# A change to a kernel

A Trainium2 kernel in raw Bass. Each change is traced through the code before it is run; then its result is given, and at the end why.

## The inputs

From the reference program:

~~~python
D_MODEL = 1024
BATCH = 1
SEQ = 512
DEPTH = 1
CTX_LEN = 256
GRID_W = 64
D_MIX = D_MODEL
RW_WIDTH = D_MIX // 2
RW_HEAD = 64
RW_HEADS = RW_WIDTH // RW_HEAD
DECAY_LORA = 64
AAA_LORA = 64
MLA_WIDTH = D_MIX - RW_WIDTH
MLA_HEADS = 8
QK_NOPE = 64
QK_ROPE = 32
QK_DIM = QK_NOPE + QK_ROPE
V_HEAD = MLA_WIDTH // MLA_HEADS
Q_LORA = 384
KV_LORA = 256
AXIS_DIM = QK_ROPE // 2
ROPE_THETA = 10000.0
Q_BLOCK = 128
NORM_EPS = 1e-6
LNX_EPS = 64e-5
ATTN_SCALE = QK_DIM ** -0.5
N_SHIFT = 3 * RW_WIDTH + 2 * DECAY_LORA + 2 * AAA_LORA
MLA_LAT = Q_LORA + KV_LORA + QK_ROPE
D_IN = N_SHIFT + RW_WIDTH + MLA_LAT + MLA_WIDTH
SPLITS = (N_SHIFT, N_SHIFT + RW_WIDTH, N_SHIFT + RW_WIDTH + MLA_LAT)
DEPTH_2 = 4
N_MIXERS = 3
HEAD_DIM = 64
MIX_WIDTH = D_MODEL
A_HEADS = 16
A_KV_HEADS = 4
A_GROUP = A_HEADS // A_KV_HEADS
A_IN = A_HEADS * HEAD_DIM + 2 * A_KV_HEADS * HEAD_DIM + MIX_WIDTH
B_HEADS = MIX_WIDTH // HEAD_DIM
WIN_H = 8
WIN_W = 16
C_HEADS = MIX_WIDTH // (2 * HEAD_DIM)
def setup_inputs(seed=0):
    out = dict(first_inputs(seed))
    for name, value in second_inputs(seed + 1).items():
        if name != "x":
            out[name + "_2"] = value
    return out
def setup_inputs(seed=0):
    import zlib
    import numpy as np
    out = dict(_drawn_inputs(seed))
    spreads = {}
    factors = {'ada_b': 3.98,
     'norm_g': 3.642,
     'rw_w2': 8.0,
     'rw_a0': 8.0,
     'rw_kk': 7.687,
     'rw_ka': 8.0,
     'rw_lnx_g': 8.0,
     'rw_lnx_b': 8.0,
     'mla_q_norm_g': 8.0,
     'mla_kv_norm_g': 8.0,
     'mla_w_uq': 4.961,
     'norm_g_2': 8.0,
     'ada_b_2': 7.901,
     'a_q_g_2': 8.0,
     'a_k_g_2': 8.0,
     'b_q_g_2': 8.0,
     'b_k_g_2': 8.0,
     'b_rpb_2': 8.0,
     'c_q_g_2': 8.0,
     'c_k_g_2': 8.0,
     'c_lam_q1_2': 64.0,
     'c_lam_k1_2': 64.0,
     'c_lam_q2_2': 7.788,
     'c_lam_k2_2': 22.007,
     'c_subln_g_2': 8.0}
    for name, (base, spread) in spreads.items():
        noise = np.random.default_rng([zlib.crc32(name.encode()), seed]).standard_normal(out[name].shape)
        drawn = base * np.exp(spread * noise) if base else spread * noise
        out[name] = jnp.asarray(drawn.astype(out[name].dtype))
    for name, factor in factors.items():
        out[name] = (out[name] * factor).astype(out[name].dtype)
    return out
~~~

## The kernel

This version passes the check below. Parts that the changes do not touch are left out, as marked.

~~~python
import math
from dataclasses import dataclass
from contextlib import ExitStack, contextmanager
import numpy as np
import concourse.bass as bass
from concourse import mybir
F32 = mybir.dt.float32
ALU = mybir.AluOpType
ACT = mybir.ActivationFunctionType
AX = mybir.AxisListType.X
P = 128
D = 1024
KT = D // P
SEQ, CTX = 512, 256
XT, CT = SEQ // P, CTX // P
NT = XT + CT
TOK = SEQ + CTX
# ... lines 18 to 23 left out
CH = 64
# ... lines 25 to 28 left out
Q_LORA, KV_LORA, QK_ROPE, QK_NOPE = 384, 256, 32, 64
# ... lines 30 to 46 left out
MASKS = ["up", "low", "up_i", "low_i"] + [f"up{m}" for m in LEVELS] + [f"low{m}" for m in LEVELS] + ["eye"]
# ... lines 48 to 74 left out
    both = np.stack([c, s]).reshape(2, NT, P, 4 * n)
# ... lines 76 to 89 left out
QCOLS, KCOLS, SPAN = 16, 32, 48
# ... lines 91 to 95 left out
        self.sem, self.base, self.count = sem, 0, 0
    def tick(self, n=1):
        self.count += n
        return self.sem, n
    def now(self):
        return self.sem, self.count
    def at(self, n):
        return self.sem, self.base + n
# ... lines 104 to 109 left out
        self.through = []
# ... lines 111 to 128 left out
        src, rows, width = self.chunks[self.sent]
        for semaphore, count in self.through[self.sent - self.SLOTS]:
            sync.wait_ge(semaphore, count)
        dst = self.slots[self.sent % self.SLOTS][:, 0:rows * width].rearrange("p (k n) -> p k n", k=rows)
        sync.dma_start(dst, src).then_inc(self.loaded[self.sent % self.SLOTS].sem, 16)
        self.sent += 1
    def get(self, eng, again=None):
        n = self.next if again is None else again
        if again is None:
            self.next += 1
        _, rows, width = self.chunks[n]
        eng.wait_ge(self.loaded[n % self.SLOTS].sem, 16 * (n // self.SLOTS + 1))
        return self.slots[n % self.SLOTS][:, 0:rows * width].rearrange("p (k n) -> p k n", k=rows)
    def release(self, *uses):
        self.through.append(uses)
class Program:
# ... lines 145 to 148 left out
        self.psum = self.stack.enter_context(nc.psum_tensor("psum", [P, 8 * 512], F32))
        self.stages = 0
    def keep(self, name, shape):
        return self.stack.enter_context(self.nc.sbuf_tensor(name, shape, F32))
    def counter(self, name):
        if name not in self.counters:
            self.counters[name] = Counter(self.stack.enter_context(self.nc.semaphore(name)))
        return self.counters[name]
    def bank(self, i, n=1):
        return self.psum[:, 512 * i:512 * (i + n)]
# ... lines 159 to 233 left out
    last = {}
# ... lines 235 to 243 left out
        last[v] = done
# ... lines 245 to 251 left out
def mod_operands(pr, dve, silu_w, pick, block, step, chunks=1):
# ... lines 253 to 258 left out
def mod_row_sums(pe, ps, silu_w, w, c=0, chunks=1):
    at = 2 * (chunks - 1 - c)
    for h in range(2):
        for j in range(4):
            k = 4 * h + j
            last = pe.matmul(ps[32 * j:32 * j + 32, :], silu_w[:, k, at:at + 32], w[:, k, :],
                             start=(h == 0), stop=(h == 1))
    return last
# ... lines 267 to 269 left out
        last = pe.matmul(ps[:, n * f:n * f + n], rows[:, P * f:P * f + P], pick[:, :], start=True, stop=True)
# ... lines 271 to 276 left out
def begin_stage(pr, out_t, bias_col, g_col):
    multiplied, copied, turned, operands = (pr.counter(s) for s in (
        "mod_multiplied", "mod_copied", "mod_turned", "mod_operands"))
    squared, rooted, scaled, flipped, moved_a, moved_v, chained, modulated = (pr.counter(n) for n in (
        "norm_squared", "norm_rooted", "norm_scaled", "norm_turned", "norm_moved_a", "norm_moved_v", "norm_chained",
        "norm_modulated"))
    with pr.stage() as (block, local):
        silu_w, pick = local("silu_wide", [P, KT, 32]), local("pick_rows", [P, 2])
# ... lines 285 to 433 left out
def layer_in_stage(pr, layer, kind, ctx_out, q_t, k_t, v_s, z_s, follow=None):
# ... lines 435 to 442 left out
    units = []
# ... lines 444 to 468 left out
    with pr.stage() as (block, local):
# ... lines 470 to 473 left out
        at = 2 * WCOLS + (2 * NT * 64 if rope else 2 * 64)
# ... lines 475 to 522 left out
        entry = Entry(scores=wait_scores,
                      second_place=lambda pe: pe.wait_ge(*z_read.at(n_z - 2)),
# ... lines 525 to 532 left out
        parts = follow(local, entry) if follow else None
# ... lines 534 to 605 left out
        def _(act):
            zs = 0
            def move(j):
# ... lines 609 to 615 left out
                src = pr.bank(j % 2)[:, :].rearrange("p (b t) -> p b t", b=4)
                if kind == "B" and ck == "k" and t < XT:
                    dst = k_t[:, 4 * part:4 * part + 4, 0:SEQ].rearrange("p b (r c) -> p b r c", c=GRID)
                    dst = dst[:, :, :, QCOLS * t:QCOLS * t + QCOLS]
                    src = src.rearrange("p b (r c) -> p b r c", c=QCOLS)
# ... lines 621 to 674 left out
        def _(pool):
# ... lines 676 to 737 left out
            for g in range(len(pairs) + 1):
                both = [i for i in (2 * g - 2, 2 * g - 1) if i in turn_no]
# ... lines 740 to 761 left out
        def _(dve):
            steps = 0
            zs = 0
# ... lines 765 to 929 left out
def bring_back(pr, sync):
    src = pr.x_aside.ap().rearrange("p (t n) -> p t n", t=NT)
    sync.dma_start(pr.X[:, :, :], src).then_inc(*pr.counter("x_back").tick(16))
def pair_units(pairs):
    units, groups = [], []
    for pair in pairs:
        tiles, group = pair["tiles"], len(groups)
# ... lines 937 to 942 left out
        groups.append(dict(dst=pair["dst"], last=len(units) - 1, z=[t["z"] for t in tiles]))
    return units, groups
def pair_attention(pr, local, pairs, next_mod, spare=None, entry=None):
    (scored, maxed, exped, filled, taken_a, taken_v, summed, scaled, mixed, finished, operands) = (
        pr.counter(s) for s in (
            "at_scored", "at_maxed", "at_exped", "at_turned", "at_moved_a", "at_moved_v", "at_chained", "at_weighted",
            "at_mixed", "at_stored", "mod_operands"))
    gate_out, columns_out = pr.counter("sub_gated"), pr.counter("mod_copied")
    rows_done, rows_taken, columns_done = pr.counter("mod_multiplied"), pr.counter("mod_taken"), pr.counter("mod_turned")
    gates_turned = pr.counter("gates_turned")
    units, groups = pair_units(pairs)
    n, n_pairs = len(units), len(units) // 2
    by_rows = units[0]["rows"] == 64
    SIDE, OUT = pr.bank(6), pr.bank(7)
    rows_at = {(2 * c + 2 if n_pairs > 12 else c): c for c in range(6 if next_mod else 0)}
    columns_at = max(rows_at, default=-2) + 1
    gates_at = {g["last"] // 2: x for x, g in enumerate(groups)}
    if spare is None:
        prob = local("prob", [P, 2, 2, TOK])
        prob_t = entry.free[:, 0:24 * P].rearrange("p (x q) -> p x q", x=24)
    else:
        flat = pr.h_t[:, :, :].rearrange("p k t -> p (k t)")
        prob = flat[:, 0:4 * TOK].rearrange("p (u m k) -> p u m k", u=2, m=2)
        prob_t = spare[:, 0:24 * P].rearrange("p (x q) -> p x q", x=24)
    gate_t = local("gate_t", [P, SEQ])
# ... lines 968 to 970 left out
    if next_mod:
        mod_rows = local("mod_rows", [P, WCOLS])
        silu_w, pick = local("silu_wide", [P, KT, 42]), local("pick_rows", [P, 12])
# ... lines 974 to 983 left out
    def blocks_of(i):
        if joined(i):
            return [(m, CTX * t + P * kt) for m in range(2) for kt in range(2) for t in range(2)]
        kts = range(units[i]["keys"] // P)
# ... lines 988 to 997 left out
        return sum(steps(x) for x in range(p))
# ... lines 999 to 1001 left out
    def tensor(pe, part):
        def wait_taken(p, e):
            pe.wait_ge(*taken_a.at(steps_before(p) + e + 1))
            pe.wait_ge(*taken_v.at(steps_before(p) + e + 1))
# ... lines 1006 to 1061 left out
        def side_free(p):
            before = [c for at, c in rows_at.items() if at < p]
# ... lines 1064 to 1067 left out
        def turn_pair(p):
            a, b = 2 * p, 2 * p + 1
            blocks = [prob[:, i % 2, m, at:at + P] for i in (a, b) for m, at in blocks_of(i)]
            zs = groups[gates_at[p]]["z"] if p in gates_at else []
# ... lines 1072 to 1077 left out
            low = [turn_bank(0, x // 8)[:, 64 * (x % 8):64 * (x % 8) + 64] for x in range(len(blocks))]
            high = [turn_bank(1, x // 8)[:, 64 * (x % 8):64 * (x % 8) + 64] for x in range(len(blocks))]
# ... lines 1080 to 1096 left out
        def do_mix(i):
# ... lines 1098 to 1107 left out
                        last = pe.matmul(OUT[64 * m:64 * m + 64, unit["at"]:unit["at"] + CTX], unit["tiles"][0]["v"][m][kt],
                                         prob_t[:, x:x + 2, :].rearrange("p x q -> p (x q)"), start=(kt == 0), stop=(kt == 1))
                last.then_inc(*mixed.tick())
                return
            kts = unit["keys"] // P
# ... lines 1113 to 1121 left out
        def sum_rows(p):
            w = pr.weights.get(pe)
            if rows_at[p] == 0:
                pe.wait_ge(*operands.at(2))
            side_free(p)
            wait_gates_out(p)
            mod_row_sums(pe, SIDE, silu_w, w, rows_at[p], 6).then_inc(*rows_done.tick())
# ... lines 1129 to 1136 left out
        if entry:
            entry.second_place(pe)
            pe.wait_ge(*exped.at(2))
# ... lines 1140 to 1154 left out
    def scalar(act, part):
        def do_exp(i, m):
            act.wait_ge(*maxed.at(2 * i + 2 - m))
            if i >= 2:
                act.wait_ge(*filled.at(steps_before(i // 2 - 1) + steps(i // 2 - 1) - (0 if i % 2 else 1)))
            if joined(i):
# ... lines 1161 to 1164 left out
                last.then_inc(*exped.tick())
                return
            keys = units[i]["keys"]
            act.activation(prob[:, i % 2, m, 0:keys], score_at(i, m), ACT.Exp, bias=neg_max[:, i % 4, m:m + 1],
                           accum_out=total[:, i % 4, m:m + 1]).then_inc(*exped.tick())
        def take_step(p, e):
            act.wait_ge(*filled.at(steps_before(p) + e + 1))
            if p:
                act.wait_ge(*mixed.at(2 * p))
            dst, src = step_out(0, e)
            act.activation(dst, src, ACT.Copy).then_inc(*taken_a.tick())
        def take_gate(group):
            if group:
                act.wait_ge(*finished.at(group))
            act.wait_ge(*gates_turned.at(group + 1))
# ... lines 1180 to 1204 left out
    def vector(dve, part, beside_second=None):
        def do_max(i, m):
            dve.wait_ge(*scored.at(2 * i + 2 - m))
            if joined(i):
                dve.tensor_reduce(neg_max[:, i % 4, 2 * m:2 * m + 2],
                                  score_at(i, m).rearrange("p (t k) -> p t k", t=2), AX, ALU.max, negate=True)\
                    .then_inc(*maxed.tick())
                return
            if i % 2:
                dve.wait_ge(*exped.at(2 * i - m))
            dve.tensor_reduce(neg_max[:, i % 4, m:m + 1], score_at(i, m), AX, ALU.max, negate=True)\
                .then_inc(*maxed.tick())
        def do_inverse(i):
            dve.wait_ge(*exped.at(2 * i + 2))
            if i >= 4:
                dve.wait_ge(*scaled.at(i - 3))
            sums = slice(0, 4 if joined(i) else 2)
            dve.reciprocal(inv[:, i % 4, sums], total[:, i % 4, sums]).then_inc(*summed.tick())
        def take_step(p, e):
            dve.wait_ge(*filled.at(steps_before(p) + e + 1))
            if p:
                dve.wait_ge(*mixed.at(2 * p))
            dst, src = step_out(1, e)
            dve.tensor_copy(dst, src).then_inc(*taken_v.tick())
        def finish(group):
            dve.wait_ge(*mixed.at(groups[group]["last"] + 1))
            dve.wait_ge(*gate_out.at(group + 1))
            dst = groups[group]["dst"]
            out, gate = OUT, gate_t[:, :]
            if units[groups[group]["last"]]["joined"]:
                out, gate = (x.rearrange("p (j q) -> p j q", j=2) for x in (out, gate))
            dve.tensor_tensor(dst, out, gate, ALU.mult).then_inc(*finished.tick())
# ... lines 1237 to 1242 left out
        for p in range(n_pairs):
            if p - 1 in gates_at:
                finish(gates_at[p - 1])
            if p:
                do_inverse(2 * p)
            take_step(p, 0)
            if p:
                do_inverse(2 * p + 1)
# ... lines 1251 to 1256 left out
            if p == 0:
                if beside_second:
                    beside_second()
                if next_mod:
                    mod_operands(pr, dve, silu_w, pick, 1, operands, 6)
                do_inverse(0)
                do_inverse(1)
            if p in rows_at:
                c = rows_at[p]
                dve.wait_ge(*rows_done.at(c + 1))
                mod_take(dve, mod_rows[:, :], SIDE, c, rows_taken.at(max(c, 1))).then_inc(*rows_taken.tick())
        finish(len(groups) - 1)
    def gpsimd(pool):
        if entry:
            entry.gates(pool)
        for i in range(n):
            pool.wait_ge(*summed.at(i + 1))
            if joined(i):
# ... lines 1275 to 1278 left out
                last.then_inc(*scaled.tick())
                continue
            z = units[i]["z"].rearrange("p (m f) -> p m f", m=2)
            pool.tensor_tensor(z, z, wide(inv[:, i % 4, 0:2], 2, 64), ALU.mult).then_inc(*scaled.tick())
    def sync(sp, part):
        if part != "rest":
            return
        if spare is None:
# ... lines 1287 to 1293 left out
        parts = pair_attention(pr, local, pairs, next_mod, spare)
# ... lines 1295 to 1312 left out
def window_pairs(q_t, k_t, v_s, v_mixed, z_s):
    pairs = []
    for j in range(8):
        rows = [slice(64 * m, 64 * m + 64) for m in range(2)]
        head = [slice(64 * (2 * j + m), 64 * (2 * j + m + 1)) for m in range(2)]
        tiles = [dict(window=None, keys=CTX, q=[q_t[s, j, P * t:P * t + P] for s in rows],
# ... lines 1319 to 1322 left out
    for j in range(8):
# ... lines 1324 to 1326 left out
        for t in range(XT):
# ... lines 1328 to 1332 left out
                         for x in range(2)] for g in grid]
            else:
                near = [[g[:, :, QCOLS * x:QCOLS * x + QCOLS] for x in range(2)] for g in grid]
            ks = [near[m] + [k_t[rows[m], j, SEQ:TOK]] for m in range(2)]
            v_near, x = {0: (v_s, 0), 1: (v_mixed, 0), 2: (v_mixed, 1), 3: (v_s, 2)}[t]
            vs = [[v_near[:, x, h], v_near[:, x + 1, h], v_s[:, XT, h], v_s[:, XT + 1, h]] for h in head]
            tiles.append(dict(window=WINDOW_KIND[t], keys=2 * CTX, q=qs, k=ks, v=vs, z=z_s[:, t, P * j:P * j + P]))
        dst = q_t[:, j, 0:SEQ].rearrange("p (r t c) -> p t r c", t=XT, c=QCOLS)
        pairs.append(dict(pair=j, tiles=tiles, dst=dst,
# ... lines 1342 to 1356 stand in the diff
        for col, tile in enumerate(pair["tiles"]):
            units.append(dict(group=len(groups), pair=pair["pair"], col=col, last=col == len(pair["tiles"]) - 1, **tile))
        groups.append(dict(dst=pair["dst"], shape=pair["shape"], last=len(units) - 1, z=[t["z"] for t in pair["tiles"]]))
# ... lines 1360 to 1377 stand in the diff
    def biased_by(i):
        return 2 * sum(u["window"] is not None for u in units[:i + 1])
    def table_of(i):
        return 3 * units[i]["pair"] + units[i]["window"]
    spare_users = sorted(at for what, at in fills.items() if what[0] == "gate" or what == "mod_cols")
    def before(at):
        return emptied.at(max((x for x in spare_users if x < at), default=0))
    final_unit = {table_of(i): i for i in range(first_x, n)}
    prob, prob2 = local("prob", [P, 3, 2 * CTX]), entry.free[:, 0:4 * CTX].rearrange("p (u k) -> p u k", u=2)
    gate_t = entry.late[0][:, 0:SEQ]
    raw = entry.late[1][:, 0:16 * SPAN].rearrange("p (m r c) -> p m r c", m=2, r=8)
    window = local("window", [P, 3 * KCOLS + 2])
    neg_max = local("neg_max", [P, 4, 2])
    total = local("total", [P, 4, 2])
    inv = local("inv_total", [P, 4, 2])
    mod_rows = entry.late[0][:, WCOLS:2 * WCOLS]
    silu_w, pick = local("silu_wide", [P, KT, 42]), local("pick_rows", [P, 12])
    def table(x):
        return entry.last[x % 4 // 2][:, 512 * (x % 2):512 * (x % 2) + 512].rearrange("p (m k) -> p m k", m=2)
    def score(i, m):
# ... lines 1398 to 1433 stand in the diff
            if i == first_x:
# ... lines 1435 to 1508 stand in the diff
                act.wait_ge(*filled.at(fills["mod_cols"]))
                act.activation(pr.mod_sums[:, :, :].rearrange("p (c f) v -> p c f v", c=6),
                               SPARE[:, 0:48].rearrange("p (f c v) -> p c f v", c=6, v=2), ACT.Copy)\
                    .then_inc(*emptied.tick())
            if i + 2 < n:
                do_exp(i + 2, 0)
                do_exp(i + 2, 1)
    def vector(dve, part, beside_second=None):
        def do_max(i, m):
            dve.wait_ge(*scored.at(2 * i + m + 1))
            if i >= first_x:
                dve.wait_ge(*masked.at(2 * table_of(i) + m + 1))
                near = score(i, m)[:, 0:256]
                dve.tensor_tensor(near, near, table(table_of(i))[:, m, :], ALU.add).then_inc(*biased.tick())
                dve.wait_ge(*biased.at(biased_by(i) + m - 1))
            last = dve.tensor_reduce(neg_max[:, i % 4, m:m + 1], score(i, m), AX, ALU.max, negate=True)
            if i in rows_at:
# ... lines 1526 to 1531 stand in the diff
                dve.wait_ge(*scaled.at(i - 3))
            dve.reciprocal(inv[:, i % 4, :], total[:, i % 4, :]).then_inc(*summed.tick())
        def finish(group):
            dve.wait_ge(*mixed.at(groups[group]["last"] + 1))
            dve.wait_ge(*emptied.at(fills["gate", group]))
            width, shape = P * len(groups[group]["z"]), groups[group]["shape"]
            dve.tensor_tensor(groups[group]["dst"], shape(OUT[:, 0:width]), shape(gate_t[:, 0:width]), ALU.mult)\
                .then_inc(*finished.tick())
        def mix_values(x, at):
            cols, late = slice(at, at + WCOLS), window[:, 3 * KCOLS:3 * KCOLS + 2]
            dve.tensor_scalar(v_mixed[:, x, cols], v_s[:, x, cols], late[:, 0:1], None, ALU.mult)\
                .then_inc(*picked.tick())
            dve.wait_ge(*picked.at(2 * x + at // WCOLS + 1))
            dve.scalar_tensor_tensor(v_mixed[:, x, cols], v_s[:, x + 1, cols], late[:, 1:2], v_mixed[:, x, cols],
                                     ALU.mult, ALU.add).then_inc(*blended.tick())
        if part == "first":
            for i in range(2):
                do_max(i, 0)
                do_max(i, 1)
            mod_operands(pr, dve, silu_w, pick, 1, operands, 6)
            return
# ... lines 1553 to 1563 stand in the diff
                mix_values((i - 2) // 4, WCOLS * ((i - 2) // 2 % 2))
            if i >= 1 and units[i - 1]["last"]:
                finish(units[i - 1]["group"])
    def gpsimd(pool):
        def mask_table(x):
            j, kind = divmod(x, 3)
            if kind == 0:
                pool.wait_ge(*raw_loaded.at(32 * (j + 1)))
            if x >= 4:
                pool.wait_ge(*biased.at(biased_by(final_unit[x - 4])))
            shift = WINDOW_SHIFT[kind]
            for m in range(2):
                src = raw[:, m, ::-1, shift:shift + KCOLS][:, :, ::-1].rearrange("p r (x s c) -> p r x s c", x=2, s=2)
                dst = table(x)[:, m, :].rearrange("p (x r s c) -> p r x s c", x=2, r=8, s=2)
                mask = window[:, KCOLS * kind:KCOLS * kind + KCOLS].rearrange("p (x s c) -> p x s c", x=2, s=2)
                for half in range(2):
                    to = 1 - half if kind == 1 else half
                    last = pool.tensor_tensor(dst[:, :, :, to, :], src[:, :, :, half, :],
                                              wide(mask[:, :, half, :], 1, 8), ALU.add)
                last.then_inc(*masked.tick())
        def scale(i):
            pool.wait_ge(*summed.at(i + 1))
            z = units[i]["z"].rearrange("p (m f) -> p m f", m=2)
            pool.tensor_tensor(z, z, wide(inv[:, i % 4, :], 2, 64), ALU.mult).then_inc(*scaled.tick())
# ... lines 1588 to 1599 left out
    def sync(sp, part):
        def load_tables(j):
            if j:
                sp.wait_ge(*masked.at(6 * j))
            for m in range(2):
                src = bass.AP(pr.rpb_wide, (2 * j + m) * 15 * QCOLS * SPAN,
                              [[SPAN, P], [QCOLS * SPAN, 8], [1, SPAN]])
                sp.dma_start(raw[:, m], src).then_inc(*raw_loaded.tick(16))
        if part == "first":
            sp.dma_start(window[:, :], pr.args["window"]).then_inc(*window_loaded.tick(16))
# ... lines 1610 to 1614 left out
        for c in range(len(rows_at)):
# ... lines 1616 to 1632 left out
def out_homes(local, tiles, z_s, k_t, v_s):
# ... lines 1634 to 1645 left out
    right = [[x if x is None else x.rearrange("p (k n) -> p k n", k=KT // 2) for x in chunk] for chunk in right]
    return left, right, terms.rearrange("p (x n) -> p x n", x=4)
def out_sevens(pr, tiles, m_t, homes):
# ... lines 1649 to 1661 left out
    def part(u, half):
        return pr.bank(4 + u % 4)[:, HALF * half:HALF * half + HALF]
    def both(u):
# ... lines 1665 to 1677 left out
    def right_sums(dve, c, w):
# ... lines 1679 to 1682 left out
        if t1 is None:
# ... lines 1684 to 1690 left out
    def seven_products(pe, c, p, w, beside=lambda at: None):
# ... lines 1692 to 1695 left out
        t1 = w[:, 0:KH, HALF:WCOLS] if t1 is None else t1
# ... lines 1697 to 1716 left out
    def take_first(act, x):
# ... lines 1718 to 1720 left out
        act.activation(p1, part(unit(x) + 1, 0), ACT.Copy).then_inc(*p1_out.tick())
# ... lines 1722 to 1729 left out
    def right_late(dve, x):
# ... lines 1731 to 1735 left out
        dve.tensor_tensor(both(hi), both(hi), terms[:, 2:0:-1, :], ALU.add).then_inc(*projected.tick())
    def left_late(dve, x):
        lo = unit(x) + 1
        dve.wait_ge(*products.at(7 * x + 7))
        dve.tensor_tensor(both(lo), both(lo), terms[:, 0:2, :], ALU.add).then_inc(*projected.tick())
    return Sevens(left_sums, right_sums, seven_products, take_first, early_sum, second_sum, right_late, left_late)
def layer_out_stage(pr, m_t, z_s, k_t, v_s):
# ... lines 1743 to 1746 left out
    with pr.stage() as (block, local):
        delta = local("delta", [P, 2, WCOLS])
        gate = local("gate", [P, D])
# ... lines 1750 to 1770 left out
        def _(act):
            act.wait_ge(*spread.at(1))
            act.activation(gate[:, :], pr.bank(0, 2), ACT.Copy).then_inc(*gates_copied.tick())
# ... lines 1774 to 1776 left out
        def _(dve):
            def gate_of(u):
# ... lines 1779 to 1783 left out
                dve.tensor_tensor(delta[:, u % 2, :], pr.bank(4 + u % 4), gate[:, cols], ALU.mult).then_inc(*gated.tick())
# ... lines 1785 to 1816 left out
def out_norm_stage(pr, tiles, m_t, bias_col, g_col, next_bank, columns=False, ctx_2=False):
    projected, gated, added = (pr.counter(s) for s in ("out_projected", "out_gated", "out_added"))
    spread, gates_copied = pr.counter("gate_spread"), pr.counter("gates_copied")
    (squared, rooted, scaled, flipped, normed_a, normed_v, chained, modulated) = (pr.counter(s) for s in (
        "norm_squared", "norm_rooted", "norm_scaled", "norm_turned", "norm_moved_a", "norm_moved_v", "norm_chained",
        "norm_modulated"))
# ... lines 1823 to 1830 left out
    with pr.stage() as (block, local):
        delta = local("delta", [P, 2, WCOLS])
        gate = local("gate", [P, 2, D])
        square = local("square", [P, D])
        ss, half, root = (local(x, [P, NT]) for x in ("sum_squares", "minus_half", "root"))
# ... lines 1836 to 2041 left out
def late_turns(pr, tiles, o_s, z_s, m_t, head_norm, square):
    squared, summed, rooted, normed, gated, turned, moved = (pr.counter(s) for s in (
        "sub_squared", "sub_summed", "sub_rooted", "sub_chained", "late_gated", "late_turned", "late_moved"))
    gain, sums, keep, half, root = head_norm
# ... lines 2046 to 2083 left out
def out_seven_stage(pr, tiles, m_t, z_s, k_t, v_s, bias_col, g_col, next_bank, columns=False, turns=None):
    projected, gated, added = (pr.counter(s) for s in ("out_projected", "out_gated", "out_added"))
    spread, gates_copied = pr.counter("gate_spread"), pr.counter("gates_copied")
    (squared, rooted, scaled, flipped, normed_a, normed_v, chained, modulated) = (pr.counter(s) for s in (
        "norm_squared", "norm_rooted", "norm_scaled", "norm_turned", "norm_moved_a", "norm_moved_v", "norm_chained",
        "norm_modulated"))
# ... lines 2090 to 2095 left out
    with pr.stage() as (block, local):
        delta = local("delta", [P, 2, WCOLS])
        gate = local("gate", [P, 2, D])
        square = local("square", [P, D])
        ss, half, root = (local(x, [P, NT]) for x in ("sum_squares", "minus_half", "root"))
# ... lines 2101 to 2342 left out
        at = 2 * NC * CH + NC * HEAD + XC * HEAD
# ... lines 2344 to 2367 left out
def shift_stage(pr, us, gate_s, masks, lora_w, ones, lnx, b):
# ... lines 2369 to 2395 left out
        at = P * ((2 * q + row) % 4)
# ... lines 2397 to 2406 left out
    mod_multiplied, operands, resets_loaded = (pr.counter(n) for n in ("mod_multiplied", "mod_operands", "pp_resets_loaded"))
    silu_w, pick, MOD = b["silu_w"], b["pick"], pr.bank(7)
# ... lines 2409 to 2420 left out
    with pr.stage() as (block, local):
# ... lines 2422 to 2463 left out
        def _(act):
            def gate(f):
# ... lines 2466 to 2490 left out
        def _(pool):
# ... lines 2492 to 2509 left out
            src = pr.args["b_rpb_2"][0].rearrange("h r c -> (h r) c").rearrange("(p two) c -> p two c", two=2)
# ... lines 2511 to 2515 left out
            src = bass.AP(pr.rpb_pad, KCOLS, [[P, 240], [1, QCOLS], [1, SPAN]])
# ... lines 2517 to 2522 left out
        def _(dve):
# ... lines 2524 to 2551 left out
            def gate(f):
# ... lines 2553 to 2562 left out
            def both(q, r):
# ... lines 2564 to 2662 left out
        at = 5 * big + small * i
        b[name] = work[:, at:at + small].rearrange("p (d c t) -> p d c t", d=2, c=XC)
    at = 0
# ... lines 2666 to 2684 left out
    v_turned, projected, lat_squared, lat_rooted, normed, turned, moved, z_read, lat_chained = (pr.counter(n) for n in (
        "pp_rate", "pj_projected", "pj_squared", "pj_rooted", "pj_normed", "pj_turned", "pj_moved", "pj_z_read",
        "pj_pool_chained"))
# ... lines 2688 to 2696 left out
    units = LATENTS[p]
    lat = [x for x, u in enumerate(units) if u[0] != "z"]
    width = {"q": Q_LORA, "kv": KV_LORA}
    columns = {"q": Q_LORA, "kv": KV_LORA + QK_ROPE, "z": RW}
    chunk_at = {"q": 1, "kv": 2, "z": 0 if p == 0 else 3}
    finished = [x for x, u in enumerate(units)
                if u in (("z", 1), ("q", XT - 1), ("kv", NT - 1), ("z", XT - 1))]
# ... lines 2704 to 2708 left out
    silu_w, pick = b["silu_w"], b["pick"]
# ... lines 2710 to 2724 left out
        half = local("minus_half", [P, 2 * NT])
# ... lines 2726 to 3038 left out
    multiplied, taken_v, taken_a, begun, identity, levelled, begun_mirrored = (pr.counter(n) for n in (
        "mm_multiplied", "mm_taken_v", "mm_taken_a", "iv_prepared", "mm_identity", "mm_levelled", "mm_mirrored"))
# ... lines 3041 to 3059 left out
    eye = masks[:, MASKS.index("eye"), :]
# ... lines 3061 to 3068 left out
    steps = [(li, m, bi) for li, m in enumerate(LEVELS[1:]) for bi in range(4)]
# ... lines 3070 to 3072 left out
    orders = [order_of(0), order_of(1)]
# ... lines 3074 to 3090 left out
        W, S, Y, U = 0, 2, 4, 6
# ... lines 3092 to 3350 left out
        pair_attention_stage(pr, pairs, next_mod=True, spare=kept)
def mla_heads_stage(pr, latent, q_t, k_t, v_s, mix_t, b, lnx, gate_s):
    (projected, taken_a, built, turned, moved_a, moved_v, chained) = (pr.counter(n) for n in (
        "pj_projected", "pj_taken_a", "pj_built", "pj_turned", "pj_moved_a",
        "pj_moved_v", "pj_chained"))
# ... lines 3356 to 3361 left out
    units = [("q", t) for t in range(XT)] + [("kv", t) for t in range(NT)]
# ... lines 3363 to 3583 left out
    units = []
# ... lines 3585 to 3594 left out
def diff_attention(pr, local, entry, layer, units, o_s, z_s, m_t, head_norm):
    (scored, maxed, exped, filled, emptied, inverted, ratioed, combined, mixed, stored, operands) = (
        pr.counter(s) for s in (
            "at_scored", "at_maxed", "at_exped", "at_turned", "at_moved_a", "at_chained", "at_weighted", "at_combined",
            "at_mixed", "at_stored", "mod_operands"))
    squared, summed, rooted, gained, normed, pool_chained, gain_loaded = (pr.counter(s) for s in (
        "sub_squared", "sub_summed", "sub_rooted", "sub_gated", "sub_chained", "sub_pool_chained", "sub_loaded"))
    gated, turned = pr.counter("out_gated"), pr.counter("out_turned")
    n = len(units)
    order = [u["tile"] for u in units if u["head"] == 0]
    TURN, OUT = pr.bank(6), pr.bank(7)
    steps = range(-2, n + 1)
# ... lines 3607 to 3610 left out
    def kts(i):
        return units[i]["keys"] // P
    def parts(i):
        return -(-kts(i) // 4)
    fills = {}
# ... lines 3616 to 3628 left out
    prob_t = entry.rows[:, 0:2 * TOK].rearrange("p (u x q) -> p u x q", u=2, x=NT)
# ... lines 3630 to 3635 left out
    silu_w, pick = local("silu_wide", [P, KT, 42]), local("pick_rows", [P, 12])
    gain, sums, keep, half, root = head_norm
# ... lines 3638 to 3654 left out
        def do_score(i):
            keys = units[i]["keys"]
            for m in range(2 if i >= 2 else 0):
                pe.wait_ge(*exped.at(2 * i + m - 2))
            for a in range(0, keys, 256):
                for m in range(2):
                    last = pe.matmul(score(i, m, a, a + 256), units[i]["q"][m], units[i]["k"][m][:, a:a + 256],
                                     start=True, stop=True)
                    if a + 256 == keys:
                        last.then_inc(*scored.tick())
        def do_turn(i, g):
            if g == 0:
                pe.wait_ge(*combined.at(i + 1))
            at = fills["probs", i, g]
            if at > 1:
                pe.wait_ge(*emptied.at(at - 1))
            for kt in range(4 * g, min(4 * g + 4, kts(i))):
                last = pe.transpose(TURN[:, P * (kt - 4 * g):P * (kt - 4 * g) + P],
                                    prob[:, i % 3, P * kt:P * kt + P], pr.eye[:, :])
            last.then_inc(*filled.tick())
# ... lines 3675 to 3742 left out
        def take_turned(i, g):
            act.wait_ge(*filled.at(fills["probs", i, g]))
            if i >= 2:
                act.wait_ge(*mixed.at(i - 1))
            a, b = 4 * g, min(4 * g + 4, kts(i))
            act.activation(prob_t[:, i % 2, a:b, :], TURN[:, 0:P * (b - a)].rearrange("p (x q) -> p x q", q=P),
                           ACT.Copy).then_inc(*emptied.tick())
# ... lines 3750 to 3787 left out
        def do_inverse(i):
            dve.wait_ge(*exped.at(2 * i + 2))
            if i >= 4:
                dve.wait_ge(*stored.at(i - 3))
            dve.reciprocal(inv[:, i % 4, :], total[:, i % 4, :]).then_inc(*inverted.tick())
# ... lines 3793 to 3910 left out
def build(nc, args, out):
    pr = Program(nc, args, out)
    a = args
    pr.X = pr.keep("x_tiles", [P, NT, D])
    pr.h_t = pr.keep("h_t", [P, KT, TOK])
    pr.par = pr.keep("params", [P, NPARAM])
# ... lines 3917 to 3926 left out
    pr.rpb_pad = nc.dram_tensor("rpb_pad", [16 * 15 * P], F32)
    pr.x_aside = nc.dram_tensor("x_aside", [P, NT * D], F32)
    pr.rpb_wide = nc.dram_tensor("rpb_wide", [16 * 15 * QCOLS * SPAN], F32)
# ... lines 3930 to 3957 left out
def kernel(**inputs):
# ... lines 3959 to 3969 left out
    args = {n: nc.dram_tensor(f"in_{n}_dram", a.shape, mybir.dt.from_np(a.dtype), kind="ExternalInput").ap()
# ... lines 3971 to 3975 left out
~~~

## The check

Each version is built for the chip and then run in the instruction-level simulator with its race detector on. The run must end, and the outputs must be finite and agree with the reference within bounds. A version can fail by a data race, a semaphore race, a deadlock, NaN or inf, wrong values, a read of memory that it has not written, or a refusal by the build. The simulator fills memory that was never written with NaN and refuses most reads of bytes that still belong to an earlier tile.

## Change 1, to the kernel above

~~~diff
--- before.py
+++ after.py
@@ -1342,15 +1342,16 @@
                           shape=lambda x: x.rearrange("p (t r c) -> p t r c", t=XT, c=QCOLS)))
     return pairs
 def window_attention(pr, local, entry, q_t, k_t, v_s, z_s):
-    (scored, biased, maxed, exped, filled, emptied, summed, scaled, mixed, finished, operands) = (
+    (scored, biased, maxed, exped, filled, emptied, taken_v, summed, scaled, mixed, finished, operands) = (
         pr.counter(s) for s in (
-            "at_scored", "at_weighted", "at_maxed", "at_exped", "at_turned", "at_moved_a", "at_chained", "at_combined",
-            "at_mixed", "at_stored", "mod_operands"))
+            "at_scored", "at_weighted", "at_maxed", "at_exped", "at_turned", "at_moved_a", "at_moved_v", "at_chained",
+            "at_combined", "at_mixed", "at_stored", "mod_operands"))
+    low_turned = pr.counter("gates_turned")
     raw_loaded, masked, window_loaded, picked, blended = (pr.counter(s) for s in (
         "table_loaded0", "table_masked", "window_loaded", "odd_copied", "queries_spread"))
     scratch = pr.h_t[:, :, :].rearrange("p k t -> p (k t)")
     v_mixed = scratch[:, 0:3 * D].rearrange("p (t n) -> p t n", t=3)
-    prob_t = scratch[:, 3 * D:5 * D].rearrange("p (u x q) -> p u x q", u=2, x=8)
+    prob_t = scratch[:, 3 * D:5 * D].rearrange("p (u h x q) -> p u h x q", u=2, h=2, x=8)
     pairs = window_pairs(q_t, k_t, v_s, v_mixed, z_s)
     units, groups = [], []
     for pair in pairs:
@@ -1360,18 +1361,19 @@
     n = len(units)
     first_x = min(i for i, u in enumerate(units) if u["window"] is not None)
     SPARE, OUT = pr.bank(6), pr.bank(7)
-    steps = range(-3, n + 1)
     rows_at = {4 + 2 * c: c for c in range(6)}
     mod_cols_at = max(rows_at)
     def kts(i):
         return units[i]["keys"] // P
-    def parts(i):
-        return -(-2 * kts(i) // 4)
+    def shared(i):
+        return units[i]["window"] is not None and i % 2 == 1
+    def taken_by_v(i):
+        return sum(shared(x) for x in range(i + 1))
     fills = {}
-    for i in steps:
-        for g in range(parts(i) if 0 <= i < n else 0):
-            fills["probs", i, g] = len(fills) + 1
-        if 1 <= i and units[i - 1]["last"]:
+    for i in range(n + 1):
+        if i < n:
+            fills["probs", i] = len(fills) + 1
+        if i and units[i - 1]["last"]:
             fills["gate", units[i - 1]["group"]] = len(fills) + 1
         if i == mod_cols_at:
             fills["mod_cols"] = len(fills) + 1
@@ -1398,36 +1400,64 @@
         return pr.bank(2 * (i % 3) + m)[:, 0:units[i]["keys"]]
     def beside(i, m):
         return pr.bank(2 * (i % 3) + m)[:, CTX:2 * CTX]
-    def turned(i, g):
-        return pr.bank(2 * (i % 3) + g)
+    def turned(i, half):
+        return pr.bank(2 * (i % 3) + half)[:, 0:CTX * kts(i) // 2]
     def prob_of(i, m):
         return prob2[:, i % 2, :] if m else prob[:, i % 3, :]
     def tensor(pe, part):
+        def wait_taken(i):
+            pe.wait_ge(*emptied.at(fills["probs", i]))
+            if shared(i):
+                pe.wait_ge(*taken_v.at(taken_by_v(i)))
         def do_score(i):
             if i >= 3:
-                pe.wait_ge(*emptied.at(fills["probs", i - 3, parts(i - 3) - 1]))
-            if i in rows_at:
-                w = pr.weights.get(pe)
-                if rows_at[i] == 0:
-                    pe.wait_ge(*operands.at(2))
-                for m in range(2):
-                    mod_row_sums(pe, beside(i, m), silu_w, w[:, :, 256 * m:256 * m + 256], rows_at[i], 6)
-                pr.weights.release(scored.at(2 * i + 2))
+                wait_taken(i - 3)
             sizes = [CTX] if i < first_x else [P, P, CTX]
             for a, size in enumerate(sizes):
                 at = sum(sizes[:a])
                 for m in range(2):
                     last = pe.matmul(score(i, m)[:, at:at + size], units[i]["q"][m], units[i]["k"][m][a],
                                      start=True, stop=True)
-                    if a == len(sizes) - 1:
+                    if a == len(sizes) - 1 and i not in rows_at:
                         last.then_inc(*scored.tick())
-        def do_turn(i):
-            pe.wait_ge(*exped.at(2 * i + 2))
-            for g in range(parts(i)):
-                for x in range(4):
-                    kt, m = 2 * g + x // 2, x % 2
-                    last = pe.transpose(turned(i, g)[:, P * x:P * x + P], prob_of(i, m)[:, P * kt:P * kt + P],
-                                        pr.eye[:, :])
+            if i in rows_at:
+                w = pr.weights.get(pe)
+                if rows_at[i] == 0:
+                    pe.wait_ge(*operands.at(2))
+                for m in range(2):
+                    mod_row_sums(pe, beside(i, m), silu_w, w[:, :, 256 * m:256 * m + 256], rows_at[i], 6)\
+                        .then_inc(*scored.tick())
+                pr.weights.release(scored.at(2 * i + 2))
+        def do_turn(i, group=None):
+            zs = [] if group is None else groups[group]["z"]
+            blocks = []
+            if i < n:
+                pe.wait_ge(*exped.at(2 * i + 2))
+                blocks = [prob_of(i, m)[:, P * kt:P * kt + P] for kt in range(kts(i)) for m in range(2)]
+            if zs:
+                pe.wait_ge(*scaled.at(groups[group]["last"] + 1))
+                pe.wait_ge(*before(fills["gate", group]))
+            low = [(SPARE[:, 64 * x:64 * x + 64], z) for x, z in enumerate(zs)]
+            low += [(turned(i, 0)[:, 64 * x:64 * x + 64], block) for x, block in enumerate(blocks)]
+            high = [(turned(i, 1)[:, 64 * x:64 * x + 64], block) for x, block in enumerate(blocks)]
+            high += [(SPARE[:, CTX + 64 * x:CTX + 64 * x + 64], z) for x, z in enumerate(zs)]
+            for x in range(len(low)):
+                last = pe.transpose(low[x][0], low[x][1][0:64, :], pr.eye[0:64, 0:64])
+                if x == len(zs) - 1:
+                    last.then_inc(*low_turned.tick())
+                if zs and blocks and x == len(low) - 1:
+                    last.then_inc(*filled.tick())
+                if not blocks:
+                    continue
+                if x == len(blocks):
+                    pe.wait_ge(*low_turned.at(group + 1))
+                last = pe.transpose(high[x][0], high[x][1][64:128, :], pr.eye[64:128, 64:128])
+                if x == len(low) - 1:
+                    last.then_inc(*filled.tick())
+            if not blocks:
+                pe.wait_ge(*low_turned.at(group + 1))
+                for to, z in high:
+                    last = pe.transpose(to, z[64:128, :], pr.eye[64:128, 64:128])
                 last.then_inc(*filled.tick())
         def do_mix(i):
             group, col = units[i]["group"], units[i]["col"]
@@ -1435,74 +1465,69 @@
                 pe.wait_ge(*blended.at(6))
             if col == 0 and group:
                 pe.wait_ge(*finished.at(group))
+            wait_taken(i)
             for kt in range(kts(i)):
-                if kt % 2 == 0:
-                    pe.wait_ge(*emptied.at(fills["probs", i, kt // 2]))
                 for m in range(2):
                     last = pe.matmul(OUT[64 * m:64 * m + 64, P * col:P * col + P], units[i]["v"][m][kt],
-                                     prob_t[:, i % 2, 2 * kt + m, :], start=(kt == 0), stop=(kt == kts(i) - 1))
+                                     prob_t[:, i % 2, :, 2 * kt + m, :], start=(kt == 0), stop=(kt == kts(i) - 1))
             last.then_inc(*mixed.tick())
-        def do_gate(group):
-            at = fills["gate", group]
-            pe.wait_ge(*scaled.at(groups[group]["last"] + 1))
-            pe.wait_ge(*before(at))
-            for x, z in enumerate(groups[group]["z"]):
-                last = pe.transpose(SPARE[:, P * x:P * x + P], z, pr.eye[:, :])
-            last.then_inc(*filled.tick())
         if part == "first":
             entry.scores(pe)
             do_score(0)
             do_score(1)
             return
-        entry.second_place(pe)
-        do_score(2)
         for i in range(n + 1):
-            if i < n:
-                do_turn(i)
+            do_turn(i, units[i - 1]["group"] if i and units[i - 1]["last"] else None)
+            if i == 0:
+                entry.second_place(pe)
+            if i + 2 < n:
+                do_score(i + 2)
             if i == 1:
                 entry.all_places(pe)
             if i >= 1:
-                if units[i - 1]["last"]:
-                    do_gate(units[i - 1]["group"])
                 do_mix(i - 1)
             if i == mod_cols_at:
                 pe.wait_ge(*maxed.at(2 * max(rows_at) + 2))
                 pe.wait_ge(*before(fills["mod_cols"]))
                 mod_columns(pe, SPARE[:, 0:48], mod_rows, pick).then_inc(*filled.tick())
-            if i + 3 < n:
-                do_score(i + 3)
     def scalar(act, part):
         def do_exp(i, m):
             act.wait_ge(*maxed.at(2 * i + m + 1))
             old = i - 2 if m else i - 3
             if old >= 0:
-                act.wait_ge(*filled.at(fills["probs", old, parts(old) - 1]))
+                act.wait_ge(*filled.at(fills["probs", old]))
             act.activation(prob_of(i, m)[:, 0:units[i]["keys"]], score(i, m), ACT.Exp, bias=neg_max[:, i % 4, m:m + 1],
                            accum_out=total[:, i % 4, m:m + 1]).then_inc(*exped.tick())
-        def take_turned(i, g):
-            act.wait_ge(*filled.at(fills["probs", i, g]))
+        def take_turned(i):
+            act.wait_ge(*filled.at(fills["probs", i]))
             if i >= 2:
                 act.wait_ge(*mixed.at(i - 1))
-            act.activation(prob_t[:, i % 2, 4 * g:4 * g + 4, :], turned(i, g).rearrange("p (x q) -> p x q", q=P),
-                           ACT.Copy).then_inc(*emptied.tick())
+            count = 2 * kts(i)
+            if shared(i):
+                dst, src = prob_t[:, i % 2, 0, 0:count, :], turned(i, 0).rearrange("p (x q) -> p x q", q=64)
+            else:
+                both = pr.bank(2 * (i % 3), 2).rearrange("p (h x q) -> p h x q", h=2, q=64)
+                dst, src = prob_t[:, i % 2, :, 0:count, :], both[:, :, 0:count, :]
+            act.activation(dst, src, ACT.Copy).then_inc(*emptied.tick())
         def take_gate(group):
             act.wait_ge(*filled.at(fills["gate", group]))
             if group:
                 act.wait_ge(*finished.at(group))
-            width = P * len(groups[group]["z"])
-            act.activation(gate_t[:, 0:width], SPARE[:, 0:width], ACT.Copy).then_inc(*emptied.tick())
+            count = len(groups[group]["z"])
+            act.activation(gate_t[:, 0:P * count].rearrange("p (x h q) -> p h x q", h=2, q=64),
+                           SPARE.rearrange("p (h x q) -> p h x q", h=2, q=64)[:, :, 0:count, :], ACT.Copy)\
+                .then_inc(*emptied.tick())
         if part == "first":
             for i in range(2):
                 do_exp(i, 0)
                 do_exp(i, 1)
             return
         if part == "between":
-            take_turned(0, 0)
+            take_turned(0)
             return
         for i in range(n + 1):
             if 1 <= i < n:
-                for g in range(parts(i)):
-                    take_turned(i, g)
+                take_turned(i)
             if 1 <= i and units[i - 1]["last"]:
                 take_gate(units[i - 1]["group"])
             if i == mod_cols_at:
@@ -1526,6 +1551,11 @@
                 half = slice(256 * m, 256 * m + 256)
                 last = mod_take(dve, mod_rows[:, half], beside(i, m), rows_at[i], maxed.at(2 * i - 2))
             last.then_inc(*maxed.tick())
+        def take_turned(i):
+            dve.wait_ge(*filled.at(fills["probs", i]))
+            dve.wait_ge(*mixed.at(i - 1))
+            dve.tensor_copy(prob_t[:, i % 2, 1, 0:2 * kts(i), :], turned(i, 1).rearrange("p (x q) -> p x q", q=64))\
+                .then_inc(*taken_v.tick())
         def do_inverse(i):
             dve.wait_ge(*exped.at(2 * i + 2))
             if i >= 4:
@@ -1553,11 +1583,13 @@
         dve.wait_ge(*window_loaded.at(16))
         do_inverse(0)
         for i in range(n + 1):
-            if i + 1 < n:
-                do_inverse(i + 1)
+            if i < n and shared(i):
+                take_turned(i)
             if i + 2 < n:
                 do_max(i + 2, 0)
                 do_max(i + 2, 1)
+            if i + 1 < n:
+                do_inverse(i + 1)
             if i == 0:
                 beside_second()
             if 2 <= i < 14 and i % 2 == 0:
~~~

### Trace

1. Hunks in order.
 - Names: `taken_v` is "at_moved_v" and `low_turned` is "gates_turned". "at_chained" and "at_combined" keep their roles. `prob_t` becomes `(u h x q)`.
 - Fills: one "probs" fill per unit. `shared(i)` is true for odd window units. `steps` and `parts` go.
 - `turned(i, half)`: bank 2*(i%3)+half, 64-column blocks.
 - Tensor: row sums come after the scores and carry the `scored` ticks. Turns split into half-partition transposes and absorb `do_gate`. `do_score` looks ahead by 2. `second_place` follows `do_turn(0)`.
 - Scalar: one `take_turned` per unit, and the gate copy is permuted.
 - Vector: new `take_turned` for shared units, and `do_inverse(i+1)` goes after `do_max(i+2)`.

2. Sizes. The context part gives 8 pairs of two tiles (16 units, first_x = 16). The window part gives 8 pairs of four, so n = 48. `scratch[:, 3*D:5*D]` holds 2048 floats = 2·2·8·64, so q = 64, and 5120 is below the 6144 columns of `h_t`. With kts = 2 there are 4 blocks, 256 columns per bank. With kts = 4 there are 8 blocks, 512 columns. Both match `CTX * kts(i) // 2`.

3. Does the permuted layout give right values? A low block is rows 0:64 of a 128×128 block, turned to [128 keys, 64 queries]; high gives queries 64..127. `prob_t[:, i % 2, :, 2 * kt + m, :]` reads h, then q, which is queries 0..127. Its [128,2,64] shape meets a flat [64,128] output; the window keys `g[:, :, QCOLS*x:...]` already feed multi-dimensional moving operands to flat score outputs, so the form is in use. Gate: z block x lands at 64x and 256+64x, and the copy sends (h,x,q) to 128x+64h+q. `finish` reads that order.

4. Fill numbers against ticks.
 - At i = 0, no group: low[0..3] and high[0..3], and `x == len(low) - 1` ticks after high[3]. One tick, probs 0.
 - At i = 2, group 0: zs = 2, blocks = 4, length 6. At x = 1 low ticks `low_turned`. At x = 4 PE waits for 1 before high[4], the first z. At x = 5 low[5] ticks `filled` (probs 2) and high[5] ticks it again (gate 0). `fills` has probs then gate.
 - At i = 20: zs = 4, blocks = 8, `low_turned` at x = 3, wait at x = 8. Satisfiable.
 - At i = 48: no blocks; low z's, wait, high z's, one tick. `fills` has only the gate there.
 - At 14: probs, gate, mod_cols; ACT ticks `emptied` in that order.

5. Does the first tick at i = 2 cover the high blocks? high[3] is issued at x = 3, before low[5]. The Trainium skill's TensorE page states that matmuls start and complete in program order and that an increment on the last is sound. ACT may read both banks then.

6. Row tiles in one PSUM bank. The PSUM page says two row tiles must not write one bank together. Low transposes (rows 0:64) go to bank 2*(i%3) and high ones (64:128) to the next, the same side as score m = 0 and m = 1. SPARE takes both kinds: low z's first, then high z's after `pe.wait_ge(*low_turned.at(group + 1))`. The next group's low z's stand behind `before(...)`, which implies the previous gate was filled and copied. Operands and eye start on matching partitions, 0 or 64. No overlap remains.

7. Row sums after scores. For i = 4, score m fills columns 0:256 of its bank, complete in one matmul each. The row sums then use 256:512. Their `start=(h == 0)` clears bits per quadrant, and j picks separate quadrants, so each two-term sum survives and score data is untouched. The m = 0 tick comes when bank 4%3·2 = 2 has no more writes; m = 1 works in bank 3. DVE therefore never reads a bank under write. Tick counts are 2i+1 and 2i+2 as before, and all rows_at units (4..14) are below 16, so no 512-wide score meets `beside`. The sums take all 128 rows, overlapping the score's rows in the array, so they cannot run beside it.

8. Reuse of banks and buffers. `do_score(i)` overwrites unit i−3's banks after `wait_taken(i - 3)`, which for 17 requires `emptied` and `taken_v` 1. For unit 17 ACT reads one bank and DVE the other, writing disjoint h halves of slot 1. Both wait `mixed` 16, so unit 15 has left slot 1. `do_mix(17)` waits both. Exp over prob slots waits `filled` of i−3 or i−2, whose ticks follow all transposes reading them.

9. `prob_t` lies in `h_t`; ACT's `take_turned(0)` can now run without `second_place` having passed. Could projections still read `h_t`? That wait is on reads of z results in PE's own queue, so their matmuls precede it in program order; no PE work stands between `do_turn(0)` and it. Probs 0's tick implies earlier matmuls are finished. `do_score(2)` still follows `second_place`, and `do_mix(0)` still follows `all_places`.

10. Cycles between engines. PE trip i needs exp(i) (ACT trip i−2), and at a pair end `scaled` i. That needs `do_inverse(i-1)`, at DVE trip i−2 after `do_max(i)`, whose scores come from PE trip i−2. DVE `take_turned(i)` needs PE's turn i and mix i−2, both earlier than anything waiting on DVE trip i. `finish` at trip i needs mix i−1, which needs ACT's and DVE's takes of i−1. No cycle among printed lines.

11. Pool placement of `mask_table` is left out. Moving `do_inverse(i+1)` behind `do_max(i+2)` makes `scaled` i+2 depend on the table for unit i+2. A table's slot is freed by a unit five before its first use (kind 0: b−5 to b; kind 1: b−4 to b+1; kind 2: b−2 to b+3), so there is room for masks well ahead. The order cannot be read.

12. Statistics. `total` slot i%4: exp(i+2) follows max(i+2) at DVE trip i, and inverse(i−2) ran at trip i−3. `inv` still waits `scaled.at(i - 3)`. The DVE copy is fp32 PSUM to SBUF, legal.

13. Weighing: no printed line fails. The riskiest access is the two row tiles into SPARE, closed by the `low_turned` wait. The remaining risk is a deadlock through the unseen Pool order. The forecast is a pass.

Verdict before the run: it passes the check (chance of passing: 80 in 100).

### Result

The version passed the check. It also gave the right result on a Trainium2 chip.

## Why change 1 passed

A near version failed with a data race:

~~~text
PsumBankConflict: PSUM bank conflict (core 0): Activation READ(psum) and the earlier PE WRITE(psum) both use PSUM bank 4, partitions 0-31, and nothing orders them: the earlier instruction is PE instruction #9395 and engine Activation is only synchronized with PE instructions through #9392.
Prior Instruction I-18203 :  PE Matmult out=[dt.float32@psum_set+2240:[[4096, 128], [1, 64]]] in=[dt.float32@eye_set:[[128, 64], [1, 64]], dt.float32@early_work_16_set+128:[[2176, 64], [1, 128]]] start_tensor_calc=True stop_tensor_calc=True is_transpose=True tile_size=(64, 128) tile_position=(0, 0) 
[cut]
~~~

From that version to this one:

~~~diff
--- before.py
+++ after.py
@@ -1446,4 +1446,6 @@
                 if x == len(zs) - 1:
                     last.then_inc(*low_turned.tick())
+                if zs and blocks and x == len(low) - 1:
+                    last.then_inc(*filled.tick())
                 if not blocks:
                     continue
@@ -1451,5 +1453,5 @@
                     pe.wait_ge(*low_turned.at(group + 1))
                 last = pe.transpose(high[x][0], high[x][1][64:128, :], pr.eye[64:128, 64:128])
-                if x == len(blocks) - 1 or x == len(low) - 1:
+                if x == len(low) - 1:
                     last.then_inc(*filled.tick())
             if not blocks:
~~~

The likeliest place to break was the split turn at a pair's end, where one loop produces two `filled` ticks. `low` starts with the z blocks, so the low probability blocks finish `len(zs)` places later than the high ones. For i = 2 there are 4 blocks and 2 z's. high[3] is the last high block, but low[4] and low[5] still write columns 128 and 192 of the unit's low bank, 2*(2%3) = 4.

The near version ticked at `x == len(blocks) - 1`, after high[3]. Its message shows PE #9395 writing `psum_set+2240`. That is 4*512 + 192, so bank 4, block 3, which is low[5] of unit 2, or of unit 8 or 14, whose turns use the same bank and lists. Activation was ordered only through #9392, likely high[3]. The Activation read is likely `take_turned`, since the message is cut before the second instruction.

This version ticks on low[5] itself through `if zs and blocks and x == len(low) - 1:`. high[3] was issued earlier, and the Trainium skill's TensorE page has matmuls complete in program order, so that tick covers both banks. The second tick, after high[5], covers SPARE for `take_gate`. The deciding rule, from the message and the PSUM page, is that a bank may not be read while PE can still write it.

The trace in hindsight. The forecast was right. Steps 4 and 5 decided it: step 4 put the first tick of i = 2 on low[5], and step 5 showed high[3] issued before it. Together they close the near version's fault, though neither spells out the low-side danger, and step 13 ranked SPARE as riskier. Step 2's two tiles per context pair, step 9's view of the projections behind `z_read`, and step 11's table order (`WINDOW_KIND` and the Pool's order of calls) rested on left-out lines. The message's block 3, written three instructions after #9392, fits the two-tile count. The pass settles the doubts about `h_t` reuse and the Pool order in the simulator. The correct result on the chip shows no harm in that run.

To carry over. When one loop interleaves two lists of different order or offset and signals each consumer separately, find the last write to every bank that consumer reads and check that the tick sits on or after it. An equal number of ticks does not show this.
